# A change to a kernel

A Trainium2 kernel in raw Bass. Each change is traced through the code before it is run; then its result is given, and at the end why.

## The inputs

From the reference program:

~~~python
D_MODEL = 1024
BATCH = 1
SEQ = 512
DEPTH = 1
DEC_BATCH = 1
DEC_SEQ = 512
PAST_LEN = 128
GRID_W = 64
ROPE_THETA = 10000.0
Q_BLOCK = 128
RMS_EPS = 1e-6
GQA_HEADS = 8
GQA_KV_HEADS = 2
GQA_HEAD_DIM = 64
MLA_HEADS = 8
MLA_Q_LORA = 256
MLA_KV_LORA = 128
MLA_NOPE = 64
MLA_ROPE = 32
MLA_V = 64
D_GQA_OUT = GQA_HEADS * GQA_HEAD_DIM
D_MLA_OUT = MLA_HEADS * MLA_V
D_MIX = D_GQA_OUT + D_MLA_OUT
IN_SPLITS = (
    GQA_HEADS * GQA_HEAD_DIM,
    GQA_KV_HEADS * GQA_HEAD_DIM,
    GQA_KV_HEADS * GQA_HEAD_DIM,
    MLA_Q_LORA,
    MLA_KV_LORA,
    MLA_ROPE,
)
D_IN = sum(IN_SPLITS)
N_EXPERTS = 16
CAPACITY_FACTOR = 2
D_FF_EXPERT = 1024
kernel_name = "hybrid_gqa_mla_ec_moe_encoder"
_drawn_inputs = setup_inputs
def setup_inputs(seed: int = 0) -> dict:
    key = jax.random.key(seed)
    ks = jax.random.split(key, 24)
    f32 = jnp.float32
    def nrm(k, shape, fan_in):
        return jax.random.normal(k, shape, f32) * (fan_in ** -0.5)
    def gain(k, n):
        return 1.0 + 0.02 * jax.random.normal(k, (n,), f32)
    return {
        'x_prompt': jax.random.normal(ks[0], (BATCH, SEQ, D_MODEL), f32),
        'x_sample': jax.random.normal(ks[1], (DEC_BATCH, DEC_SEQ, D_MODEL), f32),
        'norm_attn': gain(ks[2], D_MODEL),
        'w_in': nrm(ks[3], (D_MODEL, D_IN), D_MODEL),
        'gqa_q_norm': gain(ks[4], GQA_HEAD_DIM),
        'gqa_k_norm': gain(ks[5], GQA_HEAD_DIM),
        'mla_q_a_norm': gain(ks[6], MLA_Q_LORA),
        'mla_w_uq': nrm(ks[7], (MLA_Q_LORA, MLA_HEADS * (MLA_NOPE + MLA_ROPE)), MLA_Q_LORA),
        'mla_q_nope_norm': gain(ks[8], MLA_NOPE),
        'mla_q_pe_norm': gain(ks[9], MLA_ROPE),
        'mla_kv_a_norm': gain(ks[10], MLA_KV_LORA),
        'mla_w_ukv': nrm(ks[11], (MLA_KV_LORA, MLA_HEADS * (MLA_NOPE + MLA_V)), MLA_KV_LORA),
        'mla_k_nope_norm': gain(ks[12], MLA_NOPE),
        'mla_k_pe_norm': gain(ks[13], MLA_ROPE),
        'out_norm_a': gain(ks[14], D_GQA_OUT),
        'out_norm_b': gain(ks[15], D_MLA_OUT),
        'w_o': nrm(ks[16], (D_MIX, D_MODEL), D_MIX),
        'norm_ffn': gain(ks[17], D_MODEL),
        'w_router': nrm(ks[18], (D_MODEL, N_EXPERTS), D_MODEL),
        'w_gate': nrm(ks[19], (N_EXPERTS, D_MODEL, D_FF_EXPERT), D_MODEL),
        'w_up': nrm(ks[20], (N_EXPERTS, D_MODEL, D_FF_EXPERT), D_MODEL),
        'w_down': nrm(ks[21], (N_EXPERTS, D_FF_EXPERT, D_MODEL), D_FF_EXPERT),
    }
def setup_inputs(seed=0):
    import zlib
    import numpy as np
    out = dict(_drawn_inputs(seed))
    spreads = {}
    factors = {'gqa_q_norm': 4.338,
     'gqa_k_norm': 3.893,
     'mla_q_a_norm': 3.763,
     'mla_q_nope_norm': 4.543,
     'mla_q_pe_norm': 6.606,
     'mla_k_nope_norm': 4.623,
     'mla_k_pe_norm': 7.026,
     'out_norm_a': 4.165,
     'out_norm_b': 4.308,
     'norm_ffn': 4.272}
    for name, (base, spread) in spreads.items():
        noise = np.random.default_rng([zlib.crc32(name.encode()), seed]).standard_normal(out[name].shape)
        drawn = base * np.exp(spread * noise) if base else spread * noise
        out[name] = __import__('jax').numpy.asarray(drawn.astype(out[name].dtype))
    for name, factor in factors.items():
        out[name] = (out[name] * factor).astype(out[name].dtype)
    return out
~~~

## The kernel

This version passes the check below. Parts that the changes do not touch are left out, as marked.

~~~python
from contextlib import ExitStack
import numpy as np
import concourse.bass as bass
from concourse import mybir
F32 = mybir.dt.float32
F32R = mybir.dt.float32r
U32 = mybir.dt.uint32
ALU = mybir.AluOpType
ACT = mybir.ActivationFunctionType
AX = mybir.AxisListType
P = 128
BANK = 512
EPS = 1e-6
SETS, SEQ, D = 2, 512, 1024
GRID_W, ROPE_THETA = 64, 10000.0
TS = SEQ // P
T = SETS * TS
KD = D // P
QH, KVH, HD = 8, 2, 64
MH, Q_LORA, KV_LORA, NOPE, PE_D, VD = 8, 256, 128, 64, 32, 64
# ... lines 21 to 27 left out
UQ = MH * QK
# ... lines 29 to 34 left out
EXPERTS, FF = 16, 1024
CAP = 2 * SEQ // EXPERTS
PAIRED = 32 + EXPERTS
CHUNK = 2 * D
RING = 6
# ... lines 40 to 45 stand in the diff
LAT = D_IN - C_CQ
def rotary_tables():
    out = []
    for rot in (HD, PE_D):
        half = rot // 2
# ... lines 51 to 61 left out
class Phase:
# ... lines 63 to 66 left out
    def sem(self, name):
        self.sems.append(self.nc.alloc_semaphore(f"{name}_{self.suffix}"))
# ... lines 69 to 75 left out
        self.engine, self.sem, self.n = engine, sem, 0
# ... lines 77 to 81 left out
def build(nc, a, out):
# ... lines 83 to 86 left out
    h2_dram = nc.dram_tensor("h2", [T * P, D], F32).ap()
# ... lines 88 to 91 left out
    with ExitStack() as ctx:
        sb = lambda name, shape, dt=F32: ctx.enter_context(nc.sbuf_tensor(name, shape, dt))
        ps = ctx.enter_context(nc.psum_tensor("ps", [P, 8, BANK], F32))
        def banks(first, n):
            return ps[:, first:first + n, :].rearrange("p b c -> p (b c)")
        k = {}
        k["ident"] = sb("ident", [P, P])
        k["halves"] = sb("halves", [P, VD])
        k["tab"] = sb("tab", [P, TS, TAB])
        k["gq"] = sb("gq", [P, TS, 2, HD])
        k["gk"] = sb("gk", [P, TS, 2, HD])
        k["gqp"] = sb("gqp", [P, TS, 2, PE_D])
        k["gkp"] = sb("gkp", [P, TS, 2, PE_D])
        k["gcol"] = sb("gcol", [P, G_ROWS])
# ... lines 106 to 111 stand in the diff
        arena = shared_at + T * P * 4
        class Map:
            def __init__(self, at):
                self.at = at
            def __call__(self, name, shape, dt=F32):
                free = int(np.prod(shape[1:])) * 4
                t = nc.alloc_sbuf_tensor_at(name, shape, dt, offset=self.at)
                self.at += (free + 63) // 64 * 64
# ... lines 120 to 125 stand in the diff
        rows = Map(arena)
        pj = rows("pj", [P, TS, D_IN])
        q_rows = rows("q_rows", [P, TS, MH, QK])
        kv_rows = rows("kv_rows", [P, TS, KV_ROW])
        temps_at = max(rows.at, arena + RING * CHUNK * 4, arena + (KD * D_IN + 2 * UQ + UKV) * 4)
# ... lines 131 to 174 left out
        bm.at = max(bm.at, weights_at + (KD + 4) * D * 4)
# ... lines 176 to 223 left out
        mm = Map(arena)
        moe = {}
        moe["raw"] = [mm(f"raw{i}", [P, CHUNK]) for i in range(RING)]
        assert mm.at <= temps_at
        mm = Map(temps_at)
# ... lines 229 to 233 left out
        moe["silu"] = mm("silu", [P, FF])
        moe["h"] = mm("h", [P, FF])
        moe["hthi"] = mm("hthi", [P, KD, P], F32R)
        moe["htlo"] = mm("htlo", [P, KD, P], F32R)
# ... lines 238 to 244 stand in the diff
        raw_loaded = [ctx.enter_context(nc.semaphore(f"raw_loaded{i}")) for i in range(RING)]
        o_stored = ctx.enter_context(nc.semaphore("o_stored"))
# ... lines 247 to 250 left out
def project(phase, a, x_dram, k, tp, w, att, pj, q_rows, kv_rows, w_raw, uq_raw, ukv_raw, ps, banks, pj_dram, q_dram, kv_dram):
# ... lines 252 to 263 left out
    half = UQ // 2
    LATENTS = ((C_CQ, C_CKV), (C_CKV, C_KPE), (C_KPE, D_IN))
    sem = phase.sem
# ... lines 267 to 270 left out
    halves_ready, first_gain, first_turned, first_ready = sem("halves_ready"), sem("first_gain"), sem("first_turned"), sem("first_ready")
    ident_ready, rows_set, gt_ready, gcol_ready = sem("ident_ready"), sem("rows_set"), sem("gt_ready"), sem("gcol_ready")
    whi_done, wlo_done = sem("whi_done"), sem("wlo_done")
    ssx_done, rx_done = sem("ssx_done"), sem("rx_done")
    xt_ready, xhi_done, xlo_done = sem("xt_ready"), sem("xhi_done"), sem("xlo_done")
    lat_done, proj_done, row_copied, row_squared = (
        sem(n) for n in ("lat_done", "proj_done", "row_copied", "row_squared"))
    lat_copied, c_normed = sem("lat_copied"), sem("c_normed")
    ct_ready, chi_done, clo_done = sem("ct_ready"), sem("chi_done"), sem("clo_done")
# ... lines 280 to 284 left out
    pj_back, mla_back = sem("pj_back"), sem("mla_back")
    vsteps, psteps = sem("vector_steps"), sem("pool_steps")
    def sync_program(sp):
# ... lines 288 to 295 left out
        first = NOPE + VD
# ... lines 297 to 371 left out
    def gpsimd_program(pool):
        steps = Steps(pool, psteps)
        pool.memset(tp["grow"][:], 1.0).then_inc(rows_set, 1)
        steps.did(pool.memset(k["minus_half"][:], -0.5))
        steps.did(pool.memset(k["ident"][:], 0.0))
        steps.wait()
        pool.affine_select(out=k["ident"][:], in_=k["ident"][:], compare_op=ALU.not_equal, fill=1.0,
# ... lines 379 to 384 stand in the diff
        at = 0
        for name, n in (("gqa_q_norm", HD), ("gqa_k_norm", HD), ("mla_q_pe_norm", PE_D), ("mla_k_pe_norm", PE_D)):
            pool.dma_start(tp["gb"][:, at:at + n], a[name].partition_broadcast(P)).then_inc(tables_loaded, 16)
# ... lines 388 to 521 left out
        for _ in range(9):
# ... lines 523 to 556 left out
    def scalar_program(act):
# ... lines 558 to 574 left out
        def split_up_weights(i):
            act.wait_ge(u_loaded, 48)
            act.wait_ge(gcol_ready, 1)
            act.activation(w["uqhi"][:, i, :], uq_raw[:, i, :], ACT.Copy,
                           scale=k["gcol"][:, G_QA + i:G_QA + i + 1]).then_inc(whi_done, 1)
# ... lines 580 to 635 left out
        def rows(t):
# ... lines 637 to 692 left out
    def vector_program(dve):
# ... lines 694 to 754 left out
        def key_stats(u):
            dve.wait_ge(kv_done, 3 * u + 3 if u == LAST else 3 * u + 1)
            dve.tensor_reduce(ssk, sqk[:].rearrange("p (h c) -> p h c", h=MH), AX.X, ALU.add).then_inc(stat_k, 1)
# ... lines 758 to 770 left out
        for t in range(1, T):
# ... lines 772 to 799 left out
            if t == LAST:
                return row_stats, query_stats, key_stats, rb_done, rk_done
# ... lines 802 to 808 stand in the diff
        project_signals[n] for n in ("rows_ready", "mla_ready", "kv_done", "proj_done", "row_copied", "pj_back", "mla_back",
                                     "xlo_done", "clo_done", "halves_ready"))
    STEPS = 8
    ALL = SETS * HEADS
# ... lines 813 to 843 left out
    sem = phase.sem
# ... lines 845 to 852 left out
    def place(h):
        return (h - QH - 1) % MH
    def value_of(g):
        pj, _, kv_rows = rows_of(g)
# ... lines 857 to 893 left out
    def gpsimd_program(pool, row_roots, last_squares, query_roots, key_roots, row_norms, rotate_keys_pe, rotate_queries, rotate_keys, mla_parts):
# ... lines 895 to 912 left out
        def split_output_weights(pool, i):
            gain, raw = k["gcol"][:, G_OUT + i:G_OUT + i + 1], wo["raw"][:, i % 4, :]
# ... lines 915 to 1054 left out
    def scalar_program(act, rows, queries, keys_values, o_high, route_rest):
        def prepare(kind, g):
# ... lines 1057 to 1068 left out
            if h < QH and kind == "q":
                part = slice(HD, P) if second(kind, g) else slice(0, HD)
# ... lines 1071 to 1074 left out
            elif bare(kind, g):
                part, gain = (slice(NOPE, P), G_KN2) if second(kind, g) else (slice(0, NOPE), G_KN)
# ... lines 1077 to 1115 left out
    def vector_program(dve, row_stats, query_stats, key_stats, rb_done, rk_done, o_low, route_rest):
        def prepare(kind, g):
# ... lines 1118 to 1121 left out
            if h < QH and kind == "q":
                dst = qhi[g % 2]
                high, low = (slice(HD, P), slice(0, HD)) if second(kind, g) else (slice(0, HD), slice(HD, P))
# ... lines 1125 to 1131 left out
            elif bare(kind, g):
                part, gain = (slice(NOPE, P), G_KN2) if second(kind, g) else (slice(0, NOPE), G_KN)
                hi, lo = khi[buffer_of[g]], klo[buffer_of[g]]
                dve.scalar_tensor_tensor(out=lo[0:NOPE, :], in0=src[part, :], scalar=k["gcol"][part, gain:gain + 1],
                                         in1=hi[0:NOPE, :].bitcast(F32), op0=ALU.mult, op1=ALU.subtract).then_inc(prep_lo, 1)
            else:
                hi, lo = (qhi[g % 2], qlo[g % 2]) if kind == "q" else (khi[buffer_of[g]], klo[buffer_of[g]])
                gain = G_QN if kind == "q" else G_KN
                dve.scalar_tensor_tensor(out=lo[0:QK, :], in0=src[0:QK, :], scalar=k["gcol"][0:QK, gain:gain + 1],
                                         in1=hi[0:QK, :].bitcast(F32), op0=ALU.mult, op1=ALU.subtract).then_inc(prep_lo, 1)
# ... lines 1142 to 1144 left out
        for u in range(NU + STEPS):
            if 0 <= u - 4 < NU:
# ... lines 1147 to 1149 left out
                dve.tensor_tensor(ptlo[v // 2 % 2][:, :, cols], ps[:, T_BANKS[v % 2], :].rearrange("p (a c) -> p a c", a=TS),
                                  pthi[v // 2 % 2][:, :, cols].bitcast(F32), ALU.subtract).then_inc(ptlo_done, 1)
# ... lines 1152 to 1157 left out
            if u >= 10 and (u - 10) % TS == 0:
# ... lines 1159 to 1165 left out
                dve.tensor_tensor(pj[:, :, h * VD:(h + 1) * VD],
                                  ps[:, O_BANK, 0:TS * VD].rearrange("p (i c) -> p i c", i=TS),
                                  rsum.unsqueeze(2).to_broadcast([P, TS, VD]), ALU.mult).then_inc(o_done, 1)
# ... lines 1169 to 1178 left out
            elif u == NU + 2:
                o_low(0, 1)
        route_rest()
    attend_signals = {"exp_done": exp_done, "ptlo_done": ptlo_done, "ot_copied": ot_copied, "o_done": o_done, "score_ready": score_ready,
# ... lines 1183 to 1190 stand in the diff
        attend_signals[n] for n in ("exp_done", "ptlo_done", "ot_copied", "o_done", "score_ready", "prep_lo", "pt_ready", "wo_lo", "preps"))
    ORDER = [0, 1, 4, 5, 2, 6, 3, 7]
    PAIRS_DONE = [sum(1 for i in range(TS) if ORDER.index(i) <= j and ORDER.index(TS + i) <= j) for j in range(T)]
# ... lines 1194 to 1196 left out
    o, xr, h2, gffn, sq, wr, small, aff = (wo[n] for n in ("o", "x", "h2", "gffn", "sq", "wr", "small", "aff"))
    othi, otlo, x1, xT = (wo[n] for n in ("othi", "otlo", "x1", "h2T"))
    column = lambda at, j, n=1: small[:, at + n * j:at + n * j + n]
    sso, ro = (lambda j: column(0, j, 2)), (lambda j: column(16, j, 2))
    ss2, r2 = (lambda j: column(32, j)), (lambda j: column(40, j))
# ... lines 1202 to 1209 left out
    sem = phase.sem
    o_loaded, xr_loaded = [sem(f"o_loaded{i}") for i in range(3)], [sem(f"xr_loaded{i}") for i in range(3)]
    small_loaded, wr_scaled, aff_cleared = sem("small_loaded"), sem("wr_scaled"), sem("aff_cleared")
    x1_stored, h2_stored = [sem("x1_stored0"), sem("x1_stored1")], [sem("h2_stored0"), sem("h2_stored1")]
# ... lines 1214 to 1216 left out
    h2_scaled, h2_done = sem("h2_scaled"), sem("h2_done")
    x1t_ready, x1t_copied, x1t_half, lg_ready = sem("x1t_ready"), sem("x1t_copied"), sem("x1t_half"), sem("lg_ready")
    lmax_done, nbias_done, lexp_done, lrec_done, aff_done = sem("lmax_done"), sem("nbias_done"), sem("lexp_done"), sem("lrec_done"), sem("aff_done")
    at_ready, at_done, merged, psteps, vsteps = sem("at_ready"), sem("at_done"), sem("merged"), sem("pool_steps_r"), sem("vector_steps_r")
# ... lines 1221 to 1225 left out
        load_rows(sp, 0)
    def sync_second(sp):
        sp.wait_ge(score_ready, UNITS)
# ... lines 1229 to 1235 stand in the diff
        for j in range(3, T):
            load_chunk(sp, a, moe, raw_loaded, j - 3, GATE_UP[(j - 3) % 2], 0, (j - 3) // 2)
            sp.wait_ge(ot_ready, 2 * (j - 2))
# ... lines 1239 to 1241 left out
    def gpsimd_program(pool):
# ... lines 1243 to 1247 left out
        def group_norm(j):
            pool.wait_ge(sso_done, 2 * j + 2)
            inverse_root(ro(j), sso(j), C_K, ro_done)
# ... lines 1251 to 1257 stand in the diff
            if j < T:
                group_norm(j)
            u = j - 1
# ... lines 1261 to 1267 left out
            pool.dma_start(out_rows[ORDER[u]], x1[u % 2][:]).then_inc(x1_stored[u % 2], 16)
            pool.wait_ge(h2_scaled, u + 1)
            if u >= LAST - 1:
                pool.wait_ge(aff_done, u + 1)
            pool.tensor_tensor(h2[u % 2][:], h2[u % 2][:], gffn[:], ALU.mult).then_inc(h2_done, 1)
            pool.wait_ge(h2_done, u + 1)
            pool.dma_start(h2_rows[ORDER[u]], h2[u % 2][:]).then_inc(h2_stored[u % 2], 16)
# ... lines 1275 to 1372 left out
    def scalar_pieces(act):
        def o_high(j, b):
# ... lines 1375 to 1377 left out
            act.activation(othi[j % 2][:, 4 * b:4 * b + 4, :], OT.rearrange("p (a c) -> p a c", a=4), ACT.Copy).then_inc(othi_done, 1)
# ... lines 1379 to 1385 left out
        def x_square(j):
            act.wait_ge(sso_done, 2 * min(j + 2, T))
            act.wait_ge(x1_done, 2 * j + 2)
            act.activation(sq[:], x1[j % 2][:], ACT.Square, accum_out=ss2(j)).then_inc(ss2_done, 1)
        def x_copies(j):
            for b in range(2):
# ... lines 1392 to 1394 left out
                act.activation(xT[:, 4 * b:4 * b + 4, :], ps[:, XT[b], :].rearrange("p (a c) -> p a c", a=4), ACT.Copy).then_inc(x1t_copied, 1)
        def square_half(n):
            cols = slice(n * BANK, (n + 1) * BANK)
            act.wait_ge(x1_done, 2 * LAST + n + 1)
            act.activation(sq[:, cols], x1[LAST % 2][:, cols], ACT.Square, accum_out=last_sums[:, n:n + 1]).then_inc(ss2_done, 1)
        def copy_last_transposed():
            act.wait_ge(x1t_ready, 2 * LAST + 1)
            act.wait_ge(lg_ready, LAST)
            act.activation(xT[:, 0:4, :], ps[:, XT[0], :].rearrange("p (a c) -> p a c", a=4), ACT.Copy).then_inc(x1t_half, 1)
        def exponentials(j):
# ... lines 1405 to 1409 left out
            act.activation(pair[:, cols], LG, ACT.Exp, bias=nbias(j), scale=r2(j), accum_out=lsum(j)).then_inc(lexp_done, 1)
        def scale_rows(j):
# ... lines 1412 to 1418 stand in the diff
            for j in range(T):
                if j:
# ... lines 1421 to 1438 left out
    def vector_pieces(dve):
        steps = Steps(dve, vsteps)
        def o_low(j, b):
            dve.wait_ge(othi_done, 2 * j + b + 1)
            dve.tensor_tensor(otlo[j % 2][:, 4 * b:4 * b + 4, :], OT.rearrange("p (a c) -> p a c", a=4),
                              othi[j % 2][:, 4 * b:4 * b + 4, :].bitcast(F32), ALU.subtract).then_inc(otlo_done, 1)
        def add_first(j):
# ... lines 1446 to 1448 left out
            for n in range(2):
                cols = slice(n * BANK, (n + 1) * BANK)
                dve.scalar_tensor_tensor(out=xr[j % 3][:, cols], in0=WO[0][n], scalar=ro(j)[:, 0:1],
                                         in1=xr[j % 3][:, cols], op0=ALU.mult, op1=ALU.add).then_inc(group_added, 1)
        def add_last(n):
            cols = slice(n * BANK, (n + 1) * BANK)
            dve.wait_ge(wo_done, 2 * LAST + 2 + n)
            if n == 0:
                dve.wait_ge(x1_stored[LAST % 2], 16 * (LAST // 2))
                dve.wait_ge(ss2_done, LAST - 1)
                dve.wait_ge(x1t_ready, 2 * (LAST - 1))
                dve.wait_ge(h2_scaled, LAST - 1)
            dve.wait_ge(group_added, 2 * LAST + n + 1)
            dve.scalar_tensor_tensor(out=x1[LAST % 2][:, cols], in0=WO[1][n], scalar=ro(LAST)[:, 1:2],
                                     in1=xr[LAST % 3][:, cols], op0=ALU.mult, op1=ALU.add).then_inc(x1_done, 1)
# ... lines 1464 to 1477 left out
        def logit_bias(j):
            dve.wait_ge(lg_ready, j + 1)
            dve.tensor_reduce(lmax(j), LG, AX.X, ALU.max, negate=True).then_inc(lmax_done, 1)
            dve.wait_ge(lmax_done, j + 1)
            dve.wait_ge(r2_done, j + 1)
            dve.tensor_tensor(nbias(j), lmax(j), r2(j), ALU.mult).then_inc(nbias_done, 1)
        def affinities(j):
# ... lines 1485 to 1488 left out
            dve.tensor_tensor(pair[:, cols], pair[:, cols], lrec(j).to_broadcast([P, EXPERTS]), ALU.mult).then_inc(aff_done, 1)
# ... lines 1490 to 1496 left out
        def largest(part, tokens, r, rows=None):
            values, _ = list_of(part, r)
            steps.did(dve.max(values, k["affT"][:, tokens] if rows is None else rows))
        def find(part, tokens, r, rows=None):
# ... lines 1501 to 1504 left out
        def top_eight(part, tokens, r, rows=None):
            values, _ = list_of(part, r)
# ... lines 1507 to 1516 left out
        def merge():
            first, second = k["gates"][:, 0, :], k["gates"][:, 1, CAP - 1::-1]
            place, step = k["places"][:, 0, :], k["places"][:, 1, :]
            steps.did(dve.scalar_tensor_tensor(out=step, in0=k["idx8"][:, 1, CAP - 1::-1], scalar=float(SEQ - P),
                                               in1=place, op0=ALU.add, op1=ALU.subtract))
            steps.did(dve.tensor_tensor(k["other"][:], first, second, ALU.is_lt))
            steps.wait()
            steps.did(dve.tensor_tensor(step, step, k["other"][:], ALU.mult))
# ... lines 1525 to 1530 stand in the diff
                if j:
                    add_second(j - 1)
# ... lines 1533 to 1570 left out
    route_signals = {"merged": merged, "x1_stored": x1_stored, "h2_stored": h2_stored, "h2_done": h2_done}
    return ((sync_first, sync_second, sync_program), gpsimd_program, tensor_pieces, scalar_pieces, vector_pieces), route_signals
def experts(phase, a, k, moe, ps, banks, out, h2_dram, raw_loaded, route_signals):
    raw, hi, lo = moe["raw"], moe["hi"], moe["lo"]
    xe, xehi, xelo, silu, h, hthi, htlo, y = (moe[n] for n in ("xe", "xehi", "xelo", "silu", "h", "hthi", "htlo", "y"))
    X, G, U, Y = (0, 1), (2, 3), (4, 5), (6, 7)
    LAST = EXPERTS - 1
# ... lines 1578 to 1593 stand in the diff
    xe_loaded, xt_ready, xehi_done, xelo_done = sem("xe_loaded"), sem("xe_transposed"), sem("xehi_done"), sem("xelo_done")
    silu_done, h_done = sem("silu_done"), sem("h_done")
    ht_ready, hthi_done, htlo_done = sem("h_transposed"), sem("hthi_done"), sem("htlo_done")
# ... lines 1597 to 1599 left out
    psteps = sem("pool_steps_e")
    def sync_program(sp):
        need_split = sp.alloc_register("need_split")
        def load(e, j, name, of, i):
            sp.reg_mov(need_split, at(e, j) - RING + 1)
            sp.wait_ge(raw_loaded[0], 16)
# ... lines 1606 to 1609 left out
        with sp.Fori(1, EXPERTS) as e:
            for j in range(GU_CHUNKS):
                load(e, j, GATE_UP[j % 2], e, j // 2)
            for d in range(DOWN_CHUNKS):
                load(e, GU_CHUNKS + d, "w_down", e - 1, d)
        for d in range(DOWN_CHUNKS):
            load(EXPERTS, d, "w_down", LAST, d)
        sp.wait_ge(added_half, 32)
# ... lines 1618 to 1628 stand in the diff
            pool.reg_mov(need_output, 2 * e + 2)
            pool.wait_ge(idx_ready, 2)
            pool.wait_ge(y_free, need_free)
            pool.wait_ge(y_done, need_output)
            pool.indirect_dma_start(out, bass.IndirectOffsetOnAxis(moe["give"][:, 0:1], 0), y[:, :], None,
                                    compute_op=ALU.add).then_inc(added, 16)
            pool.wait_ge(added, 16 * e + 16)
        pool.wait_ge(hi_done, 1)
        pool.tensor_tensor(lo[0][:], raw[0][:], hi[0][:].bitcast(F32), ALU.subtract).then_inc(lo_done, 1)
        for i in range(2):
            pool.wait_ge(x1_stored[i], 16 * T // 2)
# ... lines 1640 to 1652 stand in the diff
        add_rows(LAST - 1)
        pool.wait_ge(give2_ready, 4)
        for n in range(2):
            pool.wait_ge(y_done, 2 * LAST + n + 1)
            pool.indirect_dma_start(out_halves, bass.IndirectOffsetOnAxis(moe["give2"][:, n:n + 1], 0),
                                    y[:, n * BANK:(n + 1) * BANK], None, compute_op=ALU.add).then_inc(added_half, 16)
    def tensor_program(pe):
        def transposes(src, bank, cols, ready):
            for i in range(4):
                last = pe.transpose(ps[:, bank, i * P:(i + 1) * P], src[:, cols + i * P:cols + (i + 1) * P], k["ident"][:])
            last.then_inc(ready, 1)
        def gate_up(e, i):
            first = isinstance(e, int) and e == 0
# ... lines 1666 to 1668 left out
            elif first and i == 1:
                pe.wait_ge(xelo_done, 1)
            elif i % 2 == 0:
                pe.wait_ge(xelo_done, 2 * e + i // 2 + 1)
# ... lines 1673 to 1713 left out
        def turn(e, more):
            gate_up(e, 0)
            pe.wait_ge(xelo_done, 2 * e + 2)
            for b in range(2):
                transposes(h, X[b], b * BANK, ht_ready)
            for i in range(1, 4):
                gate_up(e, i)
# ... lines 1721 to 1731 stand in the diff
            down(e, 3)
            if not more:
                pe.wait_ge(h_done, 2 * LAST + 2)
                transposes(h, X[1], BANK, ht_ready)
# ... lines 1736 to 1742 stand in the diff
            bank = G[1] if i < 2 else X[0]
            last = pe.transpose(ps[:, bank, i * P:(i + 1) * P], xe[:, i * P:(i + 1) * P], k["ident"][:])
            if i == 1:
                last.then_inc(ahead_turned, 1)
# ... lines 1747 to 1757 stand in the diff
        turn(LAST, False)
        last_down()
    def scalar_program(act):
        def split(e, j):
            s = slot_of(e, j)
            act.wait_ge(raw_loaded[s], 16 * loads_of(e, j))
            if not (isinstance(e, int) and e == 0 and j < RING):
                act.wait_ge(chunk_used, at(e, j) - RING + 1)
            act.activation(hi[s][:], raw[s][:], ACT.Copy).then_inc(hi_done, 1)
# ... lines 1767 to 1772 stand in the diff
            for n in range(2):
                act.activation(silu[:, n * BANK:(n + 1) * BANK], ps[:, gates[n], :], ACT.Silu).then_inc(silu_done, 1)
        def turn(e, more):
            for j in range(CHUNKS):
                if j == 2:
                    for b in range(2):
                        high(hthi, b, ht_ready, 2 * e - 1 + b, hthi_done)
                if j == GU_CHUNKS:
                    gate(e)
# ... lines 1782 to 1788 stand in the diff
                    split(e, j + AHEAD)
                elif more or j + AHEAD - CHUNKS < DOWN_CHUNKS:
                    split(e + 1, j + AHEAD - CHUNKS)
            act.wait_ge(chunk_used, at(e, CHUNKS))
            act.wait_ge(y_free, e)
            for n in range(2):
                act.activation(y[:, n * BANK:(n + 1) * BANK], ps[:, Y[n], :], ACT.Copy,
                               scale=moe["gT"][:, bass.ds(e - 1, 1)]).then_inc(y_done, 1)
        for j in range(RING):
            if j == 2:
                for i in range(2):
                    act.wait_ge(h2_stored[i], 16 * T // 2)
            if j == 3:
                act.wait_ge(h2_done, T)
# ... lines 1803 to 1805 left out
        act.activation(hthi[:, 0:2, :], pair(0), ACT.Copy).then_inc(ahead_high, 1)
        act.wait_ge(xt_ready, 1)
        act.activation(hthi[:, 2:4, :], pair(2), ACT.Copy).then_inc(xehi_done, 1)
# ... lines 1809 to 1811 left out
        for j in range(1, GU_CHUNKS):
            c = j + AHEAD
            if c < GU_CHUNKS:
                split(0, c)
            else:
# ... lines 1817 to 1823 stand in the diff
        turn(LAST, False)
        high(hthi, 1, ht_ready, 2 * LAST + 2, hthi_done)
        act.wait_ge(added, 16 * LAST)
        for n in range(2):
            act.wait_ge(y_half, n + 1)
            act.activation(y[:, n * BANK:(n + 1) * BANK], ps[:, G[n], :], ACT.Copy,
                           scale=moe["gT"][:, LAST:LAST + 1]).then_inc(y_done, 1)
    def vector_program(dve):
        def split(e, j):
            s = slot_of(e, j)
            dve.wait_ge(hi_done, at(e, j) + 1)
            dve.tensor_tensor(lo[s][:], raw[s][:], hi[s][:].bitcast(F32), ALU.subtract).then_inc(lo_done, 1)
        def low(dst, part, b, ready, n, done):
            dve.wait_ge(ready, n)
# ... lines 1838 to 1843 stand in the diff
                dve.wait_ge(silu_done, 2 * e + n + 1)
                dve.tensor_tensor(h[:, cols], ps[:, U[n], :], silu[:, cols], ALU.mult).then_inc(h_done, 1)
        def turn(e, more):
            for j in range(CHUNKS):
# ... lines 1848 to 1859 stand in the diff
                    split(e, j + AHEAD)
                elif more or j + AHEAD - CHUNKS < DOWN_CHUNKS:
                    split(e + 1, j + AHEAD - CHUNKS)
        dve.wait_ge(route_ready, 1)
        for n in range(SETS):
            slots, columns = slice(n * CAP, (n + 1) * CAP), ps[0:CAP, Y[0], P + 32 * n:P + 32 * n + EXPERTS]
            dve.tensor_scalar(moe["idxT"][slots, :], columns, float(n * SEQ), None, ALU.add).then_inc(idx_ready, 1)
        for n in range(SETS):
            slots, columns = slice(n * CAP, (n + 1) * CAP), ps[0:CAP, Y[0], 32 * n:32 * n + EXPERTS]
            dve.tensor_copy(moe["gT"][slots, :], columns).then_inc(gates_ready, 1)
        for n in range(SETS):
            slots, token = slice(n * CAP, (n + 1) * CAP), ps[0:CAP, Y[0], P + 32 * n + LAST:P + 32 * n + LAST + 1]
# ... lines 1872 to 1877 stand in the diff
                dve.wait_ge(x1_stored[0], 16 * T // 2)
            if j == 3:
                for c in (0, 2):
                    dve.wait_ge(xehi_done if c else ahead_high, 1)
                    dve.tensor_tensor(htlo[:, c:c + 2, :], ps[:, X[0] if c else G[1], c * P:(c + 2) * P].rearrange("p (a c) -> p a c", a=2),
                                      hthi[:, c:c + 2, :].bitcast(F32), ALU.subtract).then_inc(xelo_done if c else ahead_low, 1)
                low(htlo, hthi, 1, xehi_done, 2, xelo_done)
            split(0, j)
        for j in range(1, GU_CHUNKS):
            c = j + AHEAD
            if c < GU_CHUNKS:
                split(0, c)
            else:
# ... lines 1891 to 1897 stand in the diff
        turn(LAST, False)
        low(htlo, hthi, 1, hthi_done, 2 * LAST + 2, htlo_done)
    return sync_program, gpsimd_program, tensor_program, scalar_program, vector_program
def project_and_attend(nc, a, x_dram, k, temps, w, att, wo, pj, q_rows, kv_rows, w_raw, uq_raw, ukv_raw,
                       ps, banks, o_rows, o_stored, wo_loaded, pj_dram, q_dram, kv_dram, moe, out_rows, h2_rows, raw_loaded, out, h2_dram):
    with Phase(nc, "p") as phase:
        project_programs, signals = project(phase, a, x_dram, k, temps, w, att, pj, q_rows, kv_rows, w_raw, uq_raw, ukv_raw,
                                            ps, banks, pj_dram, q_dram, kv_dram)
# ... lines 1906 to 1912 stand in the diff
                project_programs[0](sp)
                attend_programs[0](sp, *route_sync)
                expert_programs[0](sp)
            @block.gpsimd
            def _(pool):
# ... lines 1918 to 1921 left out
            def _(pe):
# ... lines 1923 to 1925 left out
            def _(act):
# ... lines 1927 to 1929 left out
            def _(dve):
# ... lines 1931 to 1951 left out
~~~

## The check

Each version is built for the chip and then run in the instruction-level simulator with its race detector on. The run must end, and the outputs must be finite and agree with the reference within bounds. A version can fail by a data race, a semaphore race, a deadlock, NaN or inf, wrong values, a read of memory that it has not written, or a refusal by the build. The simulator fills memory that was never written with NaN and refuses most reads of bytes that still belong to an earlier tile.

## Change 1, to the kernel above

~~~diff
--- before.py
+++ after.py
@@ -40,6 +40,7 @@
 GU_CHUNKS, DOWN_CHUNKS = 8, 4
 CHUNKS = GU_CHUNKS + DOWN_CHUNKS
 GATE_UP = ("w_gate", "w_up")
+SQUARE, QUARTERS = 32, 4
 G_ATTN, G_QA, G_KVA, G_OUT, G_QN, G_KN, G_FFN, G_KN2, G_ROWS = 0, 8, 10, 11, 19, 20, 21, 29, 30
 TAB = 2 * (HD + PE_D)
 STATS = QH + KVH + 3
@@ -106,6 +107,7 @@
         k["gattn"] = sb("gattn", [P, KD])
         k["invn"] = sb("invn", [P, STATS + 2 * MH])
         k["minus_half"] = sb("minus_half", [P, 16])
+        k["row_part"] = sb("row_part", [P, SETS])
         k["gates"] = sb("gates", [PAIRED, 2, CAP])
         k["idx8"] = sb("idx8", [PAIRED, 2, CAP], U32)
         shared_at = (nc.sbuf_base + 63) // 64 * 64
@@ -120,6 +122,7 @@
                 return t
         sm = Map(shared_at)
         k["affT"] = sm("affT", [PAIRED, SEQ])
+        k["token4"] = Map(shared_at)("token4", [PAIRED, 2, QUARTERS, SQUARE])
         k["places"] = sm("places", [PAIRED, 2, CAP])
         k["other"], k["best"], k["token"] = (sm(n, [PAIRED, CAP]) for n in ("other", "best", "token"))
         assert sm.at <= arena
@@ -238,7 +241,9 @@
         moe["y"] = mm("y", [P, D])
         moe["gT"] = mm("gT", [P, EXPERTS])
         moe["idxT"] = mm("idxT", [P, EXPERTS], U32)
-        moe["take"] = mm("take", [P, 1], U32)
+        moe["xt"] = mm("xt", [P, D])
+        moe["idx4"] = mm("idx4", [P, QUARTERS, EXPERTS], U32)
+        moe["take"] = mm("take", [P, QUARTERS], U32)
         moe["give"] = mm("give", [P, 1], U32)
         moe["give2"] = mm("give2", [P, 2], U32)
         assert mm.at <= end, (mm.at, end)
@@ -379,6 +384,12 @@
                            base=0, pattern=[[-1, P]], channel_multiplier=1).then_inc(ident_ready, 1)
         pool.wait_ge(ident_ready, 1)
         pool.tensor_tensor(k["halves"][:], k["ident"][:, 0:VD], k["ident"][:, VD:P], ALU.add).then_inc(halves_ready, 1)
+        pool.wait_ge(halves_ready, 1)
+        for b in range(QUARTERS):
+            for n in range(SETS):
+                pool.wait_ge(rows_set, 1 + SETS * b + n)
+                pool.memset(k["row_part"][b * SQUARE:(b + 1) * SQUARE, n:n + 1], float(b + QUARTERS * n * SEQ)).then_inc(rows_set, 1)
+        pool.wait_ge(rows_set, 1 + SETS * QUARTERS)
         pool.dma_start(k["invn"][:], a["invn"]).then_inc(const_loaded, 16)
         pool.wait_ge(w_loaded[KD - 2], 16)
         pool.dma_start(k["tab"][:], a["tab"].rearrange("(i p) c -> p i c", p=P)).then_inc(tables_loaded, 16)
@@ -802,7 +813,7 @@
             mla_norms(t - 1)
             row_stats(t)
     signals = {"rows_ready": rows_ready, "mla_ready": mla_ready, "kv_done": kv_done, "proj_done": proj_done,
-               "row_copied": row_copied, "halves_ready": halves_ready, "pj_back": pj_back, "mla_back": mla_back, "xlo_done": xlo_done, "clo_done": clo_done}
+               "row_copied": row_copied, "halves_ready": halves_ready, "rows_set": rows_set, "pj_back": pj_back, "mla_back": mla_back, "xlo_done": xlo_done, "clo_done": clo_done}
     return (sync_program, gpsimd_program, tensor_program, scalar_program, vector_program), signals
 def attend(phase, project_signals, a, k, att, wo, ps, banks, o_rows, o_stored, wo_loaded):
     rows_ready, mla_ready, kv_done, proj_done, row_copied, pj_back, mla_back, xlo_done, clo_done, halves_ready = (
@@ -1183,8 +1194,13 @@
                       "prep_lo": prep_lo, "pt_ready": pt_ready, "wo_lo": wo_lo, "preps": len(preps)}
     return (sync_program, gpsimd_program, tensor_program, scalar_program, vector_program), attend_signals
 def load_chunk(sp, a, moe, raw_loaded, slot, name, e, i):
+    dst = moe["raw"][slot][:].rearrange("p (k n) -> p k n", k=2)
+    if isinstance(e, int) and e == 0 and name in GATE_UP:
+        rows = a[name][0].rearrange("(g l b j) n -> l b j g n", g=2, l=P // SQUARE, b=QUARTERS)
+        for part in range(P // SQUARE):
+            sp.dma_start(dst[part * SQUARE:(part + 1) * SQUARE], rows[part, i]).then_inc(raw_loaded[slot], 16)
+        return
     src = a[name][bass.ds(e, 1), 2 * i * P:2 * (i + 1) * P, :].rearrange("e (k p) n -> p (e k) n", p=P)
-    dst = moe["raw"][slot][:].rearrange("p (k n) -> p k n", k=2)
     sp.dma_start(dst, src).then_inc(raw_loaded[slot], 16)
 def route(phase, a, x_dram, k, wo, moe, ps, banks, o_rows, out_rows, h2_rows, raw_loaded, o_stored, attend_signals):
     exp_done, ptlo_done, ot_copied, o_done, score_ready, prep_lo, pt_ready, wo_lo, preps = (
@@ -1229,7 +1245,9 @@
         load_rows(sp, 1)
     def sync_program(sp):
         sp.wait_ge(exp_done, UNITS)
-        sp.dma_start(gffn[:], a["norm_ffn"].partition_broadcast(P)).then_inc(small_loaded, 16)
+        for b in range(QUARTERS):
+            sp.dma_start(gffn[:, b * D // QUARTERS:(b + 1) * D // QUARTERS].rearrange("p (c j) -> p c j", j=SQUARE),
+                         a["norm_ffn"].rearrange("(c b j) -> b c j", b=QUARTERS, j=SQUARE)[b].partition_broadcast(P)).then_inc(small_loaded, 16)
         sp.dma_start(wr[:], a["w_router"].rearrange("(k p) e -> p k e", p=P)).then_inc(small_loaded, 16)
         sp.wait_ge(o_stored, 16 * len(O_PARTS) * SETS)
         load_rows(sp, 2)
@@ -1251,7 +1269,7 @@
         for i in range(2):
             pool.memset(aff[i][:], 0.0).then_inc(aff_cleared, 1)
         group_norm(0)
-        pool.wait_ge(small_loaded, 32)
+        pool.wait_ge(small_loaded, 16 * (QUARTERS + 1))
         pool.tensor_tensor(wr[:], wr[:], k["gcol"][:, G_FFN:G_FFN + KD].unsqueeze(2).to_broadcast([P, KD, EXPERTS]),
                            ALU.mult).then_inc(wr_scaled, 1)
         for j in range(1, T + 1):
@@ -1412,7 +1430,8 @@
             act.wait_ge(r2_done, j + 1)
             if j >= 2:
                 act.wait_ge(h2_stored[j % 2], 16 * (j // 2))
-            act.activation(h2[j % 2][:], x1[j % 2][:], ACT.Copy, scale=r2(j)).then_inc(h2_scaled, 1)
+            act.activation(h2[j % 2][:].rearrange("p (b c j) -> p c b j", b=QUARTERS, j=SQUARE),
+                           x1[j % 2][:].rearrange("p (c b j) -> p c b j", b=QUARTERS, j=SQUARE), ACT.Copy, scale=r2(j)).then_inc(h2_scaled, 1)
         def rest():
             act.wait_ge(pt_ready, UNITS)
             o_squares(0)
@@ -1525,6 +1544,8 @@
             steps.did(dve.tensor_tensor(k["best"][:], first, second, ALU.max))
             steps.wait()
             dve.tensor_tensor(k["token"][:], place, step, ALU.add).then_inc(merged, 1)
+            halves = lambda ap: ap.rearrange("p (h i) -> p h i", h=2).unsqueeze(2).to_broadcast([PAIRED, 2, QUARTERS, SQUARE])
+            dve.tensor_tensor(k["token4"][:], halves(place), halves(step), ALU.add).then_inc(merged, 1)
         def rest():
             EARLY, LATE = slice(0, SEQ - P), slice(SEQ - P, SEQ)
             for j in range(LAST - 1):
@@ -1578,16 +1599,25 @@
     AHEAD = RING - 1
     OFFSET = GU_CHUNKS % RING
     TAIL = GU_CHUNKS + CHUNKS * LAST
-    merged, x1_stored, h2_stored, h2_done = (route_signals[n] for n in ("merged", "x1_stored", "h2_stored", "h2_done"))
+    merged, x1_stored, h2_stored, h2_done, rows_set = (
+        route_signals[n] for n in ("merged", "x1_stored", "h2_stored", "h2_done", "rows_set"))
     out_halves = out.rearrange("t (h c) -> (t h) c", h=2)
+    h2_quarters = h2_dram.rearrange("t (b c) -> (t b) c", b=QUARTERS)
+    xt, idx4 = moe["xt"], moe["idx4"]
+    PART = D // QUARTERS
+    GATHERED = 16 * QUARTERS
+    turned_rows = xt[:].rearrange("p (a c i) -> p c a i", a=QUARTERS, i=SQUARE)
+    by_quarter = lambda ap: ap.rearrange("p c (a i) -> p c a i", a=QUARTERS)
     def at(e, j):
         return j if isinstance(e, int) and e == 0 else CHUNKS * e - DOWN_CHUNKS + j
     def slot_of(e, j):
         return j % RING if isinstance(e, int) and e == 0 else (j + OFFSET) % RING
     def loads_of(e, j):
+        parts = P // SQUARE
         if isinstance(e, int) and e == 0:
-            return j // RING + 1
-        return CHUNKS // RING * e + (j - DOWN_CHUNKS) // RING + 1
+            return parts * (j // RING + 1)
+        first = 2 if slot_of(e, j) < GU_CHUNKS - RING else 1
+        return CHUNKS // RING * e + (j - DOWN_CHUNKS) // RING + 1 + (parts - 1) * first
     sem = phase.sem
     hi_done, lo_done, chunk_used = sem("hi_done"), sem("lo_done"), sem("chunk_used")
     route_ready, gates_ready, idx_ready = sem("route_ready"), sem("gates_ready"), sem("idx_ready")
@@ -1618,11 +1648,14 @@
     def gpsimd_program(pool):
         need_copied, need_free, need_output = (pool.alloc_register(n) for n in ("need_copied", "need_free", "need_output"))
         def gather(e):
-            pool.tensor_copy(moe["take"][:], moe["idxT"][:, bass.ds(e, 1)]).then_inc(psteps, 1)
+            pool.wait_ge(idx_ready, SETS + QUARTERS)
+            pool.tensor_copy(moe["take"][:].unsqueeze(2), idx4[:, :, bass.ds(e, 1)]).then_inc(psteps, 1)
             pool.reg_mov(need_copied, e)
-            pool.wait_ge(idx_ready, 2)
+            pool.wait_ge(idx_ready, SETS + QUARTERS)
             pool.wait_ge(psteps, need_copied)
-            pool.indirect_dma_start(xe[:, :], None, h2_dram, bass.IndirectOffsetOnAxis(moe["take"][:, 0:1], 0)).then_inc(xe_loaded, 16)
+            for q in range(QUARTERS):
+                pool.indirect_dma_start(xe[:, q * PART:(q + 1) * PART], None, h2_quarters,
+                                        bass.IndirectOffsetOnAxis(moe["take"][:, q:q + 1], 0)).then_inc(xe_loaded, 16)
         def add_rows(e):
             pool.tensor_copy(moe["give"][:], moe["idxT"][:, bass.ds(e, 1)]).then_inc(y_free, 1)
             pool.reg_mov(need_free, e + 1)
@@ -1640,13 +1673,12 @@
             pool.wait_ge(h2_stored[i], 16 * T // 2)
         pool.wait_ge(idx_ready, 2)
         pool.indirect_dma_start(xe[:, :], None, h2_dram, bass.IndirectOffsetOnAxis(moe["idxT"][:, 0:1], 0)).then_inc(xe_loaded, 16)
-        for e in range(1, 3):
-            pool.wait_ge(xt_ready, 2 * e)
-            pool.wait_ge(xe_loaded, 16 * e)
-            gather(e)
+        pool.wait_ge(xt_ready, 2)
+        gather(1)
+        pool.wait_ge(xt_ready, 3)
+        gather(2)
         with pool.Fori(2, LAST) as e:
-            pool.wait_ge(xt_ready, 2 * e + 2)
-            pool.wait_ge(xe_loaded, 16 * e + 16)
+            pool.wait_ge(xt_ready, e + 2)
             gather(e + 1)
             add_rows(e - 2)
         add_rows(LAST - 2)
@@ -1721,11 +1753,7 @@
             pe.wait_ge(htlo_done, 2 * e)
             down(e, 0)
             down(e, 1)
-            if more:
-                pe.wait_ge(xe_loaded, 16 * e + 32)
-                for b in range(2):
-                    transposes(xe, X[b], b * BANK, xt_ready)
-            else:
+            if not more:
                 pe.wait_ge(h_done, 2 * LAST + 1)
                 transposes(h, X[0], 0, ht_ready)
             down(e, 2)
@@ -1736,7 +1764,12 @@
         pe.wait_ge(merged, 1)
         pe.transpose(ps[0:CAP, Y[0], P:P + PAIRED], k["token"][:], k["ident"][0:PAIRED, 0:PAIRED])
         pe.transpose(ps[0:CAP, Y[0], 0:PAIRED], k["best"][:], k["ident"][0:PAIRED, 0:PAIRED]).then_inc(route_ready, 1)
-        for _ in range(26):
+        pe.wait_ge(merged, 2)
+        for n in range(2):
+            last = pe.transpose(ps[:, U[0], 64 * n:64 * n + PAIRED], k["token4"][:, n].rearrange("p b i -> p (b i)"),
+                                k["ident"][0:PAIRED, 0:PAIRED])
+        last.then_inc(route_ready, 1)
+        for _ in range(24):
             pe.transpose(ps[:, G[0], 0:P], k["ident"][:], k["ident"][:])
         pe.wait_ge(xe_loaded, 16)
         for i in range(4):
@@ -1747,11 +1780,8 @@
         last.then_inc(xt_ready, 1)
         transposes(xe, X[1], BANK, xt_ready)
         pe.wait_ge(give2_ready, 4)
+        pe.wait_ge(idx_ready, SETS + QUARTERS)
         for i in range(4):
-            if i == 3:
-                pe.wait_ge(xe_loaded, 32)
-                for b in range(2):
-                    transposes(xe, X[b], b * BANK, xt_ready)
             gate_up(0, i)
         with pe.Fori(1, LAST) as e:
             turn(e, True)
@@ -1767,6 +1797,9 @@
         def high(dst, b, ready, n, done):
             act.wait_ge(ready, n)
             act.activation(dst[:, 4 * b:4 * b + 4, :], ps[:, X[b], :].rearrange("p (a c) -> p a c", a=4), ACT.Copy).then_inc(done, 1)
+        def rows_high(e, b):
+            act.wait_ge(xt_ready, e + 2)
+            act.activation(by_quarter(xehi[:, 4 * b:4 * b + 4, :]), turned_rows[:, 4 * b:4 * b + 4], ACT.Copy).then_inc(xehi_done, 1)
         def gate(e):
             act.wait_ge(chunk_used, at(e, GU_CHUNKS))
             gates = Y if isinstance(e, int) and e == 0 else G
@@ -1782,7 +1815,7 @@
                 if j == GU_CHUNKS + 2:
                     if more:
                         for b in range(2):
-                            high(xehi, b, xt_ready, 2 * e + 3 + b, xehi_done)
+                            rows_high(e + 1, b)
                     else:
                         high(hthi, 0, ht_ready, 2 * LAST + 1, hthi_done)
                 if j + AHEAD < CHUNKS:
@@ -1817,7 +1850,7 @@
                 split(1, c - GU_CHUNKS)
             if j == GU_CHUNKS - 2:
                 for b in range(2):
-                    high(xehi, b, xt_ready, b + 3, xehi_done)
+                    rows_high(1, b)
         gate(0)
         with act.Fori(1, LAST) as e:
             turn(e, True)
@@ -1838,6 +1871,14 @@
             cols = slice(4 * b, 4 * b + 4)
             dve.tensor_tensor(dst[:, cols, :], ps[:, X[b], :].rearrange("p (a c) -> p a c", a=4),
                               part[:, cols, :].bitcast(F32), ALU.subtract).then_inc(done, 1)
+        def rows_low(e, b):
+            dve.wait_ge(xehi_done, 2 * e + 1 + b)
+            cols = slice(4 * b, 4 * b + 4)
+            dve.tensor_tensor(by_quarter(xelo[:, cols, :]), turned_rows[:, cols], by_quarter(xehi[:, cols, :].bitcast(F32)),
+                              ALU.subtract).then_inc(xelo_done, 1)
+        def turn_rows(e):
+            dve.wait_ge(xe_loaded, GATHERED * e + 16)
+            dve.transpose(xt[:], xe[:]).then_inc(xt_ready, 1)
         def product(e):
             for n in range(2):
                 cols = slice(n * BANK, (n + 1) * BANK)
@@ -1848,12 +1889,14 @@
                 if j == 2:
                     for b in range(2):
                         low(htlo, hthi, b, hthi_done, 2 * e - 1 + b, htlo_done)
+                if j == GU_CHUNKS - 3 and more:
+                    turn_rows(e + 1)
                 if j == GU_CHUNKS:
                     product(e)
                 if j == GU_CHUNKS + 2:
                     if more:
                         for b in range(2):
-                            low(xelo, xehi, b, xehi_done, 2 * e + 3 + b, xelo_done)
+                            rows_low(e + 1, b)
                     else:
                         low(htlo, hthi, 0, hthi_done, 2 * LAST + 1, htlo_done)
                 if j + AHEAD < CHUNKS:
@@ -1872,6 +1915,12 @@
             for m in range(2):
                 dve.tensor_scalar(moe["give2"][slots, m:m + 1], token, 2.0, float(2 * n * SEQ + m),
                                   ALU.mult, ALU.add).then_inc(give2_ready, 1)
+        dve.wait_ge(route_ready, 2)
+        dve.wait_ge(rows_set, 1 + SETS * QUARTERS)
+        for q in range(QUARTERS):
+            n, half = q // 2, q % 2
+            dve.tensor_scalar(idx4[:, q, :], ps[:, U[0], 64 * half + 32 * n:64 * half + 32 * n + EXPERTS], float(QUARTERS),
+                              k["row_part"][:, n:n + 1], ALU.mult, ALU.add).then_inc(idx_ready, 1)
         dve.wait_ge(lo_done, 1)
         for j in range(1, RING):
             if j == RING - 1:
@@ -1891,7 +1940,9 @@
                 split(1, c - GU_CHUNKS)
             if j == GU_CHUNKS - 2:
                 for b in range(2):
-                    low(xelo, xehi, b, xehi_done, b + 3, xelo_done)
+                    rows_low(1, b)
+            elif j == GU_CHUNKS - 3:
+                turn_rows(1)
         product(0)
         with dve.Fori(1, LAST) as e:
             turn(e, True)
@@ -1906,7 +1957,7 @@
         attend_programs, attend_signals = attend(phase, signals, a, k, att, wo, ps, banks, o_rows, o_stored, wo_loaded)
         (route_sync, route_gpsimd, route_tensor, route_scalar, route_vector), route_signals = route(
             phase, a, x_dram, k, wo, moe, ps, banks, o_rows, out_rows, h2_rows, raw_loaded, o_stored, attend_signals)
-        expert_programs = experts(phase, a, k, moe, ps, banks, out, h2_dram, raw_loaded, route_signals)
+        expert_programs = experts(phase, a, k, moe, ps, banks, out, h2_dram, raw_loaded, {**route_signals, "rows_set": signals["rows_set"]})
         with nc.Block() as block:
             @block.sync
             def _(sp):
~~~

### Trace

1. Hunks in diff order.
- Constants: `SQUARE=32`, `QUARTERS=4`.
- Buffers: `row_part` [128,2]; `token4` [48,2,4,32] laid over `affT`; `xt` [128,1024]; `idx4` [128,4,16]; `take` becomes [128,4].
- `project` on gpsimd: eight memsets of `row_part` counted on `rows_set`; the signal is exported.
- `load_chunk`: a static expert 0 gate/up chunk becomes four DMAs, each adding 16 to `raw_loaded[slot]`.
- `route`: `gffn` arrives in four DMAs, `small_loaded` target 80; h2 columns are permuted.
- `merge`: writes `token4`, second `merged`.
- `experts`: new `loads_of`; four quarter gathers per later expert; `xt_ready` gets one count per later expert.
- PE: `xe` transposes for experts 1 to 15 removed; two `token4` transposes into `U[0]` (bank 4).
- ACT and DVE: `rows_high`, `rows_low`, `turn_rows`, four `idx4` ops on `idx_ready`.

2. Do the indices select the right rows? Column 32b+i of `token4[:, n]` carries slot 32n+i. After the transpose, `U[0]` columns 64·half+32n+e hold the token of set n, expert e. Then `idx4[32b+i,q,e]` = 4·token + b + 4·n·512, with n=q//2. That is row (t,b) of `h2_quarters` for slot 32q+i. The largest index is 4·1023+3 = 4095, inside the 4096 rows.

3. Does the permutation close? h2 stores original column 128c+32b+j at 256b+32c+j, and `gffn` gets the same `(c b j)` order. After a quarter gather, `xe[32b+i, 256q+32c+j]` is feature 128c+32b+j of slot 32q+i. VectorE transposes each 32x32 block independently, as the Trainium skill states (VectorE, the three transpose paths). So `xt[32b+j, 256q+32c+i]` is that feature, and `turned_rows` reads it as p c a i. Experts 1 to 15 receive the right operand.

4. Expert 0 still gathers whole, permuted rows. Stored chunk 2b+g, partition 32l+j, is original row 512g+128l+32b+j. `rows[part, i]` with `(g l b j)` takes exactly l=part, b=i, k=g. The weights match, and the down weights stay plain.

5. `loads_of`: e=0, j=0 gives 4 and j=6 gives 8. Turn 1, j=0: slot 2, 2−1+1+3 = 5, which is 4+1 loads. Turn 1, j=4: slot 0, 2+0+1+6 = 9, which is 8+1. Turn 2, j=0 gives 7. ACT therefore waits for all parts before each split.

6. Gather counts. The first gather brings `xe_loaded` to 16; gather(1) to 80; `turn_rows(1)` waits 64+16 = 80. Turn 7 waits for 64·8+16 = 528, and turn 14 for 976. `xt_ready` is 2 after expert 0, 3 after `turn_rows(1)`, e+2 after `turn_rows(e)`. gather(2) waits 3; the pool loop at e=14 waits 16 and gathers 15. `take` and `xe` are overwritten only after the previous gather landed and was transposed. The `psteps` target e is the number of copies made.

7. Can this cycle? ACT at the end of turn e needs `y_free` e, from add_rows(e−1). That follows gather(e+2), which waits `xt_ready` e+3 from `turn_rows(e+1)`, run at DVE j=5 of turn e. That op needs gather(e+1), released by `turn_rows(e)`. At the end, turn 14 needs add_rows(13), after the loop. No cycle.

8. Overwrites after the removed PE transposes. `xehi` for e+1 is written at ACT j=10, after `gate(e)` waited for `chunk_used` at(e,8), so `gate_up(e, ...)` has read it. `xelo` follows `product(e)`. In turn 0, `rows_high(1)` comes before `gate(0)`, but expert 0 reads `hthi` and `htlo`, so `xehi` is free. `xt` is rewritten by `turn_rows(e+1)` only after `rows_low(e,1)` waited for `xehi_done` 2e+2, which covers ACT's reads. The X banks are still covered by `pe.wait_ge(xelo_done, 2 * e + 2)`.

9. `U[0]`: PE writes it after `merged` 2; DVE reads after `route_ready` 2; `gate_up(0, ...)` follows `pe.wait_ge(idx_ready, SETS + QUARTERS)`. Warm-up transposes use bank 2. `token4` covers 1024 of the 2048 bytes of `affT`; `merge` comes after the list searches on the same engine, with `steps.wait()` between. `row_part` is guarded by `rows_set` 9 = 1+8. `small_loaded` 80 equals five DMAs.

10. Space: `xt` adds 4096 bytes and `idx4` 256; `end` is not printed, so no total can be formed. The Trainium skill does not say whether the block transpose takes fp32.

11. Now the waits on `raw_loaded` that the diff leaves alone. `load` in the experts' sync program has `sp.wait_ge(raw_loaded[0], 16)`. Before the change, one DMA filled slot 0, so 16 meant exactly that DMA. Now `load_chunk(..., 0, 0)` issues four DMAs from SP, each with `.then_inc(raw_loaded[slot], 16)`. Does anything SP has waited for by then prove all four complete? The printed waits between are on `ot_ready`, from PE, which does not read `raw`; whether they prove the four complete in another way stays open here. The split waits of `load` come with `need_split`, in lines left out, after this wait.

12. If nothing that SP has waited for by then proves the four complete, the count 16 at the first `load` (j=6) can be met by any of the four transfers, or by a mixture of their per-engine increments. The Trainium skill's DMA page states that completion is not FIFO per issuing engine, and that two DMAs in flight on one semaphore can fill each other's count. Is data harmed? If the unprinted split waits are on `lo_done`, slot 0 is reused only after `lo[0]`, hence after ACT saw 64. No bytes are lost, yet the wait itself has become ambiguous, which a semaphore race check looks for. The other multi-DMA semaphores here (`small_loaded` 80, `xe_loaded` 80) are waited for at full totals.

13. Weighing: index arithmetic, permutation, counts, buffer reuse and engine cycles all close. The one place that does not close is the wait for 16 on a semaphore fed by four unordered 16s. Whether the detector reports it depends on its treatment of transfers from one queue, which is not shown. Space and transpose dtype are smaller risks. The forecast is a semaphore race on `raw_loaded[0]`, with a substantial chance of a pass.

Verdict before the run: it fails with a semaphore race (chance of passing: 42 in 100).

### Result

The version passed the check. It also gave the right result on a Trainium2 chip.

## Why change 1 passed

A near version failed with a data race:

~~~text
RaceCondition: Serialization hazard (Pool instruction with Q7 core 0 writing SBUF partitions 96-111 then Pool instruction with Q7 core 6 writing SBUF partitions 96-111): the earlier instruction is Pool instruction #18 and engine Pool is only synchronized with Pool instructions through #17 when the current instruction issues; two Q7 cores both reading, or both writing, the same 16 SBUF partitions at the same time can corrupt data and hang the Pool engine (seen on trn2 hardware). Make the Pool engine wait for the earlier instruction's completion before it issues the current one.
Earlier instruction:
[cut]
~~~

From that version to this one:

~~~diff
--- before.py
+++ after.py
@@ -390,4 +390,5 @@
                 pool.wait_ge(rows_set, 1 + SETS * b + n)
                 pool.memset(k["row_part"][b * SQUARE:(b + 1) * SQUARE, n:n + 1], float(b + QUARTERS * n * SEQ)).then_inc(rows_set, 1)
+        pool.wait_ge(rows_set, 1 + SETS * QUARTERS)
         pool.dma_start(k["invn"][:], a["invn"]).then_inc(const_loaded, 16)
         pool.wait_ge(w_loaded[KD - 2], 16)
~~~

The fragile place is the new Pool loop over `row_part`. Its memsets start at partitions 0, 32, 64 and 96. Since Q7 cores count from the operand's start partition, the memset at 96 has core 0 writing partitions 96-111, and a Pool instruction over all 128 partitions has core 6 there. The message states the rule: two cores writing the same 16 partitions at once can corrupt data and hang Pool, and Pool is to wait for the earlier instruction's completion before it issues the current one. The Trainium skill's GPSIMD page agrees that consecutive Pool instructions are no barrier.

Inside the loop, `pool.wait_ge(rows_set, 1 + SETS * b + n)` covers each preceding memset: `grow` gives 1 and the targets run from 1 to 8. `halves_ready` covers the full-width add before the loop. The last memset brings the count to 9, which on Pool only the added `pool.wait_ge(rows_set, 1 + SETS * QUARTERS)` awaits. Without it Pool went on to later work unsynchronized. The message says Pool was synchronized through #17 but not #18. Instruction #18 has core 0 on partitions 96-111, so it starts at partition 96, and the one added wait, which awaits the last memset, removes the fault: #18 is that memset. The later instruction has core 6 there, so it starts at partition 0; the part shown does not name it.

The trace in hindsight. The end of step 12 and step 13 went wrong. They took `sp.wait_ge(raw_loaded[0], 16)` for a semaphore race because four DMAs feed it, without settling whether the waits that SP had passed by then prove all four complete. ACT reads slot 0 only after `act.wait_ge(raw_loaded[s], 16 * loads_of(e, j))`, which is 64, and `lo_done` follows `hi_done`. `need_split` is set just before, so reuse of the slot likely hangs on the split; step 12 said this itself, and step 13 still forecast a semaphore race.

Step 9 closed `row_part` with "guarded by `rows_set` 9 = 1+8". That covers DVE's read only. The Pool neighbours, memsets at start partitions 32, 64 and 96 beside full-width instructions, were never examined. The printed waits before, inside and after the loop would have shown both hazard and protection. Step 10 left the fp32 block transpose open; the build and both runs accepted it.

To carry over. When Pool instructions with non-zero start partitions are added, check that a completion wait separates each from its Pool neighbours, the last one included. Before calling an early DMA count a race, check whether the waits that the engine has already passed prove those DMAs complete, and whether each increment that the wait did not count is ordered after the wait or after the increments it counted.
